# A change to a kernel

A Trainium2 kernel in raw Bass. Each change is traced through the code before it is run; then its result is given, and at the end why.

## The inputs

From the reference program:

~~~python
D_MODEL = 1024
BATCH = 1
SEQ = 512
DEPTH = 1
HEAD_DIM = 64
A_HEADS = 6
A_BRANCHES = ((128, 1), (512, 4), (2048, 16))
B_HEADS = 4
B_KEY_DIM = 32
B_VAL_DIM = 64
B_GATE_RANK = 16
B_GATE_TAU = 16.0
B_CHUNK = 16
C_HEADS = 6
C_BLOCK = 256
C_TOPK = 3
C_QCHUNK = 16
REL_BUCKETS = 32
REL_MAX_DIST = 2048
D_FF = 4 * D_MODEL
EPS = 1e-6
NEG_INF = -1e30
A_WIDTH = A_HEADS * HEAD_DIM
B_QK = B_HEADS * B_KEY_DIM
B_WIDTH = B_HEADS * B_VAL_DIM
C_WIDTH = C_HEADS * HEAD_DIM
MIX_WIDTH = A_WIDTH + B_WIDTH + C_WIDTH
IN_SIZES = (A_WIDTH, A_WIDTH, A_WIDTH, B_QK, B_QK, B_WIDTH, B_WIDTH, B_GATE_RANK, C_WIDTH, C_WIDTH, C_WIDTH)
IN_WIDTH = sum(IN_SIZES)
DEPTH_2 = 2
CTX_LEN = 256
GRID_W = 64
FOURIER_GROUPS = 4
FOURIER_GD = 64
FOURIER_W = FOURIER_GROUPS * FOURIER_GD
ATT_HEADS = 8
ATT_KV_HEADS = 2
ATT_GROUP = ATT_HEADS // ATT_KV_HEADS
ATT_W = ATT_HEADS * HEAD_DIM
ATT_KV_W = ATT_KV_HEADS * HEAD_DIM
HG_HEADS = 4
HG_DK = 64
HG_DV = 64
HG_W = HG_HEADS * HG_DK
def setup_inputs(seed=0):
    out = dict(first_inputs(seed))
    for name, value in second_inputs(seed + 1).items():
        if name != "x":
            out[name + "_2"] = value
    return out
def setup_inputs(seed=0):
    import zlib
    import numpy as np
    out = dict(_drawn_inputs(seed))
    spreads = {}
    factors = {'norm1_w': 2.951,
     'gla_b_a': 3.081,
     'gla_norm_w': 6.65,
     'q_norm_2': 8.0,
     'k_norm_2': 8.0,
     'hg_norm_2': 7.691,
     'final_norm_2': 2.707}
    for name, (base, spread) in spreads.items():
        noise = np.random.default_rng([zlib.crc32(name.encode()), seed]).standard_normal(out[name].shape)
        drawn = base * np.exp(spread * noise) if base else spread * noise
        out[name] = __import__('jax').numpy.asarray(drawn.astype(out[name].dtype))
    for name, factor in factors.items():
        out[name] = (out[name] * factor).astype(out[name].dtype)
    return out
~~~

## The kernel

This version passes the check below. Parts that the changes do not touch are left out, as marked.

~~~python
import math
from contextlib import ExitStack
import numpy as np
import concourse.bass as bass
from concourse import mybir
F32 = mybir.dt.float32
F32R = mybir.dt.float32r
I32 = mybir.dt.int32
ALU = mybir.AluOpType
ACT = mybir.ActivationFunctionType
AX = mybir.AxisListType
P = 128
D = 1024
KT = D // P
SEQ = 512
CTX = 256
TOK = SEQ + CTX
# ... lines 18 to 21 left out
PW = 256
# ... lines 23 to 30 left out
LAYERS = 2
STRIP = 640
Z_FLOOR = -43.0
EXP_CAP = 85.0
SUB = 16
CH = 32
# ... lines 37 to 43 stand in the diff
    phases = {}
    def t_panel(w, col, cols, writer, tile, parts, row=0, kt=KT):
        return (w, row, kt, col, cols, [("T", m, writer, tile + m, parts) for m in range(cols // P)])
    def tok_panel(w, col, cols, out, tiles):
        return (w, 0, KT, col, cols, [("tok", t, "tok", out, None) for t in tiles])
# ... lines 49 to 86 left out
    return phases
def panel_places():
    places, size = {}, {}
    for name, panels in w_panels().items():
# ... lines 91 to 100 stand in the diff
             for (w, row, c0), (at, kt, ncol) in panel_places().items() if w == name]
    return np.concatenate(parts)
def blocks_kernel(nc, dram, out_t):
    phases = w_panels()
    places = panel_places()
    def panel_src(w, row, c0):
        o, kt, ncol = places[w, row, c0]
        return dram[w][o:o + P * kt * ncol].rearrange("(p k n) -> p k n", p=P, k=kt)
# ... lines 109 to 127 stand in the diff
        fence = ctx.enter_context(nc.sbuf_tensor("fence", [P, (nc.sbuf_usable_end - base) // 4 - 32], F32))
        del fence
        def put(name, shape, dt=F32, offset=None):
            size = 4 * math.prod(shape[1:])
            if offset is None:
                offset = at[0]
# ... lines 134 to 136 left out
        class Signal:
            def __init__(self, handle, base=0, tally=None):
                self.sem, self.base, self.tally = handle, base, [0] if tally is None else tally
            def at(self, n):
                return self.base + n
            def up(self):
                self.tally[0] += 1
                return self.tally[0]
        def sem(name):
            return Signal(ctx.enter_context(nc.semaphore(name)))
        x, _ = put("x", [P, KT, SEQ])
        xc, xc_at = put("xc", [P, KT, CTX])
        raw, raw_at = put("raw", [P, 3, KT, PW])
        w_hi, w_at = put("w_hi", [P, 2, KT, PW], F32R)
        w_lo, _ = put("w_lo", [P, 2, KT, PW], F32R)
        a_hi, hi_at = put("a_hi", [P, KT, TOK], F32R)
        a_lo, lo_at = put("a_lo", [P, KT, TOK], F32R)
        proj, proj_at = put("proj", [P, 17, TOK])
        tok_at = proj_at + 15 * TOK * 4
        tok2 = nc.alloc_sbuf_tensor_at("tok2", [P, NT, 384], F32, offset=tok_at)
        at[0] = proj_at + 54 * 1024
# ... lines 158 to 161 left out
        cols, _ = put("cols", [P, NCOLS])
        ident, _ = put("ident", [P, P])
        ones, _ = put("ones", [P, P])
        head_mean, _ = put("head_mean", [P, P])
        ones_r, _ = put("ones_r", [P, P], F32R)
# ... lines 167 to 174 stand in the diff
        s_at = at[0]
        assert s_at + 15 * 1024 <= nc.sbuf_usable_end, (s_at, nc.sbuf_usable_end)
        def over(name, shape, offset, dt=F32):
            assert offset + 4 * math.prod(shape[1:]) <= nc.sbuf_usable_end
            return nc.alloc_sbuf_tensor_at(name, shape, dt, offset=offset)
        K = 1024
        sq = over("sq", [P, 2, TOK], s_at)
        tmp = over("tmp", [P, 2, TOK], s_at + 6 * K)
        rstd = over("rstd", [P, TOK], s_at + 12 * K)
        pt = over("pt", [P, 2, 2, SEQ], s_at)
# ... lines 185 to 193 stand in the diff
        final_sq = [over(f"final_sq{k}", [P, SEQ], lo_at + (5 + k) * TOK * 4) for k in range(2)]
        final_root = over("final_root", [P, SEQ], s_at)
        roots, both_scales, eps_sq = small[:, 128:136], small[:, 136:144], small[:, 144:145]
        turned_ident = over("turned_ident", [P, P], s_at + 14 * K)
# ... lines 198 to 244 left out
        r_tmp = over("r_tmp", [P, SEQ], tok_at)
        r_cos = over("r_cos", [P, SEQ], tok_at + 2 * K)
        r_sin = over("r_sin", [P, SEQ], tok_at + 4 * K)
        turn = over("turn", [P, P], tok_at + 6 * K)
# ... lines 249 to 254 stand in the diff
        s_load = sem("constants_loaded")
        s_raw = [sem(f"raw_loaded{i}") for i in range(3)]
        s_four_tables = [sem(f"fourier_tables_loaded{l}") for l in range(LAYERS)]
# ... lines 258 to 270 stand in the diff
        s_out = sem("output_stored")
        s_end = {e: sem(f"stage_end_{e}") for e in ("pe", "act", "dve")}
        a_step = sem("act_step")
        v_step = sem("dve_step")
# ... lines 275 to 281 left out
        def stage_end(eng, name):
            stage_of[name] += 1
            eng.drain().then_inc(s_end[name].sem, 1)
            eng.wait_ge(s_end["pe"].sem, stage_of[name])
            eng.wait_ge(s_end["act"].sem, stage_of[name])
            eng.wait_ge(s_end["dve"].sem, stage_of[name])
        jobs = []
        for name in order:
            for i in where[name]:
                if stream[i][0] == "ada":
                    continue
                w, row, kt, c0, ncol, js = stream[i]
                for j in js:
                    jobs.append((i, j))
        ACT_WRITES = ("proj", "tok")
        third_of_in2 = {where[f"in2_{l}"][2]: l for l in range(LAYERS)}
        s_rope_tables = [sem(f"rotary_tables_loaded{l}") for l in range(LAYERS)]
# ... lines 299 to 305 stand in the diff
            job_of.setdefault(i, []).append(n)
            if j[2] in ACT_WRITES:
                n_act += 1
                freed.append((s_fa, n_act))
# ... lines 310 to 316 stand in the diff
                n_dve += 1
                freed.append((s_fd, n_dve))
        slot_of, before_in = [], []
# ... lines 320 to 343 left out
        def span(parts):
            return slice(SEQ if "x" not in parts else 0, TOK if "c" in parts else SEQ)
        block = ctx.enter_context(nc.Block())
        @block.sync
        def _(sp):
            sp.dma_start(cols[:], dram["cols"]).then_inc(s_cols.sem, 16)
            for c in range(X_CHUNKS):
                sp.dma_start(x[:, 2 * c:2 * c + 2, :], dram["x"][:, 2 * c:2 * c + 2, :]).then_inc(s_x[c].sem, 16)
            for n, panel in enumerate(stream):
                if n == 1:
# ... lines 354 to 363 stand in the diff
                    l = after_scans[n] - 1
                    sp.wait_ge(s_end["pe"].sem, 3 + 2 * l)
                    for dst, src in ((f_feat[:], dram["f_feat"]), (w_four[:], dram[f"w_four_{l}"].rearrange("(h p) n -> p h n", p=P)),
                                     (f_tab[:], dram["f_tab"]), (f_tab_c[:], dram["f_tab_c"])):
                        sp.dma_start(dst, src).then_inc(s_four_tables[l].sem, 16)
                    sp.wait_ge(s_free.sem, s_free.at(after_scans[n]))
                if n >= 3:
                    if stream[n - 3][0] == "ada":
                        sp.wait_ge(s_ada.sem, ada_rank[n - 3] + 1)
                    else:
# ... lines 374 to 380 stand in the diff
                    src = panel_src(w, row, c0)
                    sp.dma_start(raw[:, n % 3, 0:kt, 0:ncol], src).then_inc(s_raw[n % 3].sem, 16)
        N_CONST = 7
# ... lines 384 to 412 left out
        def local(stage, name):
            kind, i = stage
            if (kind, name) not in stage_sems:
                stage_sems[kind, name] = sem(f"{kind}_{name}")
            shared = stage_sems[kind, name]
            return Signal(shared.sem, sum(int(made(kind, j, name)) for j in range(i)), shared.tally)
# ... lines 419 to 433 left out
        def norm_square(a, st, parts, k):
# ... lines 435 to 439 left out
            for n, (src, own, dst, c) in enumerate(parts_of(parts)):
                end = n == len(parts) - 1
                tell = sqd if end else a_step
# ... lines 443 to 463 left out
        def norm_act(a, st, parts, vec, then=None):
# ... lines 465 to 490 left out
        def norm_dve(v, st, parts, vec):
            scaled, high, low = (local(st, s) for s in ("scaled", "high", "low"))
            root = local(st, "root")
            turns = [(n, part, k) for n, part in enumerate(parts_of(parts)) for k in range(KT)]
            def lower(n, part, k):
                src, own, dst, c = part
# ... lines 497 to 499 left out
                nc.vector.scalar_tensor_tensor(a_lo[:, k, dst], tmp[:, k % 2, dst], vec(k, c)[1],
                                                    a_hi[:, k, dst].bitcast(F32), ALU.add, ALU.subtract).then_inc(low.sem, 1)
                v.wait_ge(low.sem, low.up())
            for m, (n, part, k) in enumerate(turns):
                src, own, dst, c = part
                v.wait_ge(root.sem, root.at(n + 1))
                nc.vector.scalar_tensor_tensor(tmp[:, k % 2, dst], src[:, k, own], vec(k, c)[0],
                                                    rstd[:, dst], ALU.mult, ALU.mult).then_inc(scaled.sem, 1)
# ... lines 508 to 511 left out
        def final_dve(v, st, name):
            root = local(st, "root")
            v.wait_ge(root.sem, root.at(1))
            for k in range(KT):
                done = local(st, "done") if st[0] == "norm" else v_step
                r = rstd if st[0] == "norm" else final_root
                nc.vector.scalar_tensor_tensor(x[:, k, :], x[:, k, :], col(name, k), r[:, 0:SEQ],
                                                    ALU.mult, ALU.mult).then_inc(done.sem, 1)
# ... lines 520 to 538 left out
        def pass_tick(beside, n=1):
            for _ in range(n):
                if beside is not None:
                    next(beside, None)
# ... lines 543 to 549 stand in the diff
                m = rank[i]
                hi, lo = w_hi[:, m % 2], w_lo[:, m % 2]
                b_hi, b_lo = operand(i)
                p.wait_ge(s_lo.sem, m + 1)
                def product(n, k, only=None):
                    kind, idx, writer, tile, parts = jobs[n][1]
                    ps = slot(n)
# ... lines 557 to 568 left out
                    if k == kt - 1 and only in (None, last_part):
                        mm.then_inc(s_acc.sem, 1)
                    if only in (None, "x") and (kind == "T" or k % 4 == 3):
                        pass_tick(beside)
                def slot_free(n):
                    if before_in[n] is not None:
                        sem_, count_ = freed[before_in[n]]
# ... lines 576 to 607 left out
                else:
                    for n in job_of[i]:
                        slot_free(n)
                        for k in range(kt):
# ... lines 612 to 674 stand in the diff
            i = mains[m]
            w, row, kt, c0, ncol, _ = stream[i]
            a.wait_ge(s_raw[i % 3].sem, s_raw[i % 3].at(16 * (i // 3 + 1)))
            if m >= 2:
                if job_of[mains[m - 2]][-1] + 1 > 0:
                    a.wait_ge(s_acc.sem, s_acc.at(job_of[mains[m - 2]][-1] + 1))
            nc.scalar.activation(w_hi[:, m % 2, 0:kt, 0:ncol], raw[:, i % 3, 0:kt, 0:ncol], ACT.Copy).then_inc(s_hi.sem, 1)
            a.wait_ge(s_hi.sem, s_hi.up())
        later_split = [rank[where[name][0]] for name in ("out1", "out2_0", "out2_1")]
        def gemm_act(a, name, norms=(), beside=None, context=None):
            first_block = name == "in1"
            if name.startswith("out"):
# ... lines 687 to 693 stand in the diff
                ncol = stream[i][4]
                for n in job_of[i]:
                    kind, idx, writer, tile, parts = jobs[n][1]
                    ps = slot(n)
                    pass_tick(beside, KT if kind == "T" else 2)
                    if norms and writer.startswith("resid"):
                        if tile == 0 and not name.startswith("out"):
                            nc.scalar.preload_act_table_set("natural_log_exp_and_others")
                        if name != "ff1_1":
                            a.wait_ge(freed[n][0].sem, freed[n][1])
                        for norm in norms:
# ... lines 705 to 713 stand in the diff
                        if first_block and (tile < 3 or 11 <= tile < 14):
                            scale = HD ** -0.5
                        if first_block and tile == 6:
                            scale = 32 ** -0.5
                        gate = tile in ((8, 9) if first_block else (13, 14))
                        nc.scalar.activation(dst, ps[:, span(parts)], ACT.Silu if gate else ACT.Copy, scale=scale).then_inc(s_fa.sem, 1)
# ... lines 720 to 722 left out
                    elif writer == "tok":
                        dst = (tok1 if first_block else tok2)[:, idx, tile:tile + ncol]
                        nc.scalar.activation(dst, ps[:, 0:ncol], ACT.Copy).then_inc(s_fa.sem, 1)
                        a.wait_ge(s_fa.sem, s_fa.up())
                    elif writer == "gate":
                        if hid_count(n) > 0:
# ... lines 729 to 737 stand in the diff
                run(beside)
        hid_index = {}
        silu_index = {}
        for n, (i, j) in enumerate(jobs):
            if j[2] in ("relu2", "up"):
                hid_index[n] = len(hid_index)
            if j[2] == "gate":
# ... lines 745 to 751 stand in the diff
                if late is not None and (i is None or stream[i][0] == "ada"):
                    ada_dve(v, late)
                    late = None
                if i is None:
                    break
                if stream[i][0] == "ada":
                    late = i
                if stream[i][0] == "ada":
                    continue
                for n in job_of[i]:
                    kind, idx, writer, tile, parts = jobs[n][1]
                    if writer in ACT_WRITES or writer == "gate":
                        continue
                    if writer.startswith("resid") and tile >= 2:
                        for norm in norms:
                            norm_add(v, *norm, tile - 1)
                    v.wait_ge(s_acc.sem, s_acc.at(n + 1))
                    ps = slot(n)
                    pp = parts_of(parts)
                    sp_ = span(parts)
                    if writer.startswith("resid"):
                        for q, (dst, own, src, c) in enumerate(pp):
                            tell = s_fd if q == len(pp) - 1 else v_step
                            if writer == "resid":
                                nc.vector.tensor_tensor(dst[:, tile, own], ps[:, src], dst[:, tile, own], ALU.add).then_inc(tell.sem, 1)
                                v.wait_ge(tell.sem, tell.up())
                            else:
                                o = (16 if writer == "resid_a" else 40) + tile
                                nc.vector.scalar_tensor_tensor(dst[:, tile, own], ps[:, src], mods[:, l, o, c:c + 1],
                                                                    dst[:, tile, own], ALU.mult, ALU.add).then_inc(tell.sem, 1)
                                v.wait_ge(tell.sem, tell.up())
# ... lines 783 to 794 stand in the diff
                        v.wait_ge(s_relu.sem, s_relu.up())
                    v.wait_ge(s_hhi.sem, s_hhi.at(h + 1))
                    nc.vector.tensor_tensor(hid_lo[:, tile, sp_], tmp[:, h % 2, sp_],
                                                 hid_hi[:, tile, sp_].bitcast(F32), ALU.subtract).then_inc(low.sem, 1)
                    v.wait_ge(low.sem, low.up())
# ... lines 800 to 910 left out
        def att_pe(p, st, plan, end=1.0):
# ... lines 912 to 922 left out
            def scores(u):
# ... lines 924 to 932 left out
                ps = scores_ps(plan, u)
# ... lines 934 to 938 left out
            def turned(s):
# ... lines 940 to 952 left out
                for h in range(2):
                    ps = turned_ps(2 * s + h)
# ... lines 955 to 984 left out
            def sums(g):
# ... lines 986 to 993 left out
                for part in range(1 if causal else 2):
                    for h in range(2):
                        src = acc(plan, g, h) if part == 0 else pt[:, s % 2, h, :]
# ... lines 997 to 1018 left out
        def att_dve(v, st, plan, end=1.0):
# ... lines 1020 to 1022 left out
            def maximum(u):
# ... lines 1024 to 1028 left out
                ps = scores_ps(plan, u)
# ... lines 1030 to 1040 left out
            for s in range(att_ticks(plan)):
# ... lines 1042 to 1046 left out
                late = 1 if causal else 3
# ... lines 1048 to 1053 left out
        def att_pool(pool, st, plan, end=1.0):
# ... lines 1055 to 1067 left out
            def add(s):
# ... lines 1069 to 1094 left out
        def att_act(a, st, plan, end=1.0):
# ... lines 1096 to 1098 left out
            def strip(head):
                src = bass.AP(bias_dram, head * STRIP, [[1, P], [1, SEQ]])
# ... lines 1101 to 1201 left out
        def scan_dve(v, st, ss):
# ... lines 1203 to 1328 left out
            R = lambda n: local(("read", st[1]), n)
# ... lines 1330 to 1347 left out
        def scan_act(a, st, ss):
# ... lines 1349 to 1405 left out
            R = lambda n: local(("read", st[1]), n)
# ... lines 1407 to 1426 left out
        def scan_pe(p, st, ss):
# ... lines 1428 to 1430 left out
            def step(n, k):
# ... lines 1432 to 1436 left out
                if k == 6:
# ... lines 1438 to 1441 left out
                    order = [("cross", 0, CH), ("left", 0, SUB), ("right", SUB, CH)] if s.back else [("all", 0, CH), ("cross", SUB, CH)]
                    for what, lo, hi in order:
                        for t in range(s.n_out):
                            for j in range(4):
                                c0 = P * t + CH * j
# ... lines 1447 to 1481 left out
                if k == 10:
# ... lines 1483 to 1493 left out
                    def incoming(t, j, r, close):
                        o = (r // 2) * s.own // 4 + CH * t
                        c0 = P * t + CH * j
# ... lines 1497 to 1520 left out
            R = lambda n: local(("read", st[1]), n)
# ... lines 1522 to 1536 left out
        def mix_act(a, i):
            M = lambda n: local(("mix", i), n)
            for k in range(KT):
                src = mix_source(i, k)
                n = TOK if i == 1 else SEQ
                nc.scalar.activation(a_hi[:, k, 0:n], src, ACT.Copy).then_inc(M("high").sem, 1)
        def mix_dve(v, i):
            M = lambda n: local(("mix", i), n)
            for k in range(KT):
                src = mix_source(i, k)
                n = TOK if i == 1 else SEQ
                v.wait_ge(M("high").sem, M("high").at(k + 1))
                nc.vector.tensor_tensor(a_lo[:, k, 0:n], src, a_hi[:, k, 0:n].bitcast(F32), ALU.subtract).then_inc(M("low").sem, 1)
# ... lines 1550 to 1583 left out
                    mm.then_inc(S("feat").sem, 1)
# ... lines 1585 to 1615 left out
                    a.wait_ge(S("feat").sem, S("feat").at(t + 1))
# ... lines 1617 to 1640 left out
        def early_pe(p, l):
            S = lambda n: local(("early", l), n)
            plan = att2[l]
            for tick in range(early_ticks(l)):
# ... lines 1645 to 1667 left out
                if 0 <= u < len(plan["units"]) and not odd:
                    g, _, i, part = plan["units"][u]
# ... lines 1670 to 1721 left out
        def early_dve(v, l):
# ... lines 1723 to 1725 left out
            def maximum(u):
                g, _, i, part = plan["units"][u]
# ... lines 1728 to 1752 left out
                        gain = col("kn", l) if tile == 6 else qn_scaled[:, l:l + 1]
# ... lines 1754 to 1785 left out
        def _(pool):
            def split(i):
                w, row, kt, c0, ncol, _ = stream[i]
# ... lines 1789 to 1791 left out
                for piece in range(pieces):
                    ks = slice(piece * kt // pieces, (piece + 1) * kt // pieces)
                    tell = s_lo if piece == pieces - 1 else o_step
                    pool.tensor_tensor(w_lo[:, m % 2, ks, 0:ncol], raw[:, i % 3, ks, 0:ncol],
                                       w_hi[:, m % 2, ks, 0:ncol].bitcast(F32), ALU.subtract).then_inc(tell.sem, 1)
# ... lines 1797 to 1806 left out
        def _(p):
            p.wait_ge(s_setup.sem, 1)
# ... lines 1809 to 1820 left out
            for l in range(LAYERS):
# ... lines 1822 to 1826 left out
                for g in range(3):
                    gemm_pe(p, f"ff2_{l}_{g}", [(("norm", 5 + 2 * l), "xc" if l == 0 else "x")] if g == 2 else ())
            stage_end(p, "pe")
# ... lines 1830 to 1841 stand in the diff
            run(norm_act(a, ("norm", 0), "x", norm_plan("norm1")[1], "in1"))
            a.wait_ge(local(("setup", 0), "bias_out").sem, local(("setup", 0), "bias_out").at(2))
            act.dma_start(bias_dram[:, :], bias_row[:]).then_inc(s_load_bias.sem, 16)
            act.dma_start(turned_ident[:], dram["turned_ident"]).then_inc(s_turned_ident.sem, 16)
# ... lines 1846 to 1850 left out
            act.dma_start(xc[:], dram["xc"]).then_inc(local(("load", 0), "ctx").sem, 16)
            gemm_act(a, "out1", [(("norm", 1), "x")])
            run(norm_act(a, ("norm", 1), "x", norm_plan("norm2")[1], "ff1_0"))
            nc.scalar.activation(roots, cols[:, COLS["final1"][0]:COLS["final1"][0] + KT], ACT.Square).then_inc(a_step.sem, 1)
# ... lines 1855 to 1885 left out
        def _(dve):
# ... lines 1887 to 1892 left out
            v.wait_ge(v_step.sem, v_step.up())
            nc.vector.memset(lbs[:], 0.0).then_inc(v_step.sem, 1)
# ... lines 1895 to 1902 stand in the diff
            v.wait_ge(v_step.sem, v_step.up())
            v.wait_ge(s_cols.sem, s_cols.at(16))
            o = COLS["lb"][0]
            lbv = cols[:, o:o + 8].rearrange("p (d l h) -> p d l h", d=2, l=2)
            sg = small[:, 48:52].rearrange("p (d h) -> p d h", d=2)
            nc.vector.tensor_tensor(sg, lbv[:, :, 1, :], lbv[:, :, 0, :], ALU.subtract).then_inc(s_setup.sem, 1)
# ... lines 1909 to 1915 stand in the diff
            v.wait_ge(v_step.sem, v_step.up())
            for k in range(1, KT - 1):
# ... lines 1918 to 1921 left out
            for c in range(2):
                half = slice(c * STRIP // 2, (c + 1) * STRIP // 2)
                nc.vector.tensor_tensor(bias_row[:, half], PS[c][0:12, 512:512 + STRIP // 2], bias_add[:, half],
                                        ALU.add).then_inc(local(("setup", 0), "bias_out").sem, 1)
# ... lines 1926 to 1930 left out
            gemm_dve(v, "out1", norms=[(("norm", 1), "x")])
            norm_dve(v, ("norm", 1), "x", norm_plan("norm2")[1])
            nc.vector.memset(eps_sq, EPS * EPS).then_inc(v_step.sem, 1)
            v.wait_ge(v_step.sem, v_step.up())
            def plus_one(l, c0):
                w = mods[:, l, c0:c0 + 8, :]
                nc.vector.tensor_scalar(w, w, 1.0, None, ALU.add).then_inc(v_step.sem, 1)
                v.wait_ge(v_step.sem, v_step.up())
# ... lines 1939 to 1945 stand in the diff
                    v.wait_ge(v_step.sem, v_step.up())
# ... lines 1947 to 1957 stand in the diff
                branch(scan_dve(v, ("scan", 1 + l), scans[l]), other_dve(v, l))
                stage_end(v, "dve")
# ... lines 1960 to 2015 left out
def kernel(**inputs):
# ... lines 2017 to 2021 left out
    feat = lambda a: _np.asarray(a).reshape(-1, P).T
    per_head = lambda a: _np.tile(a.T, (2, 1))
    packed = {
        "norm1": feat(g["norm1_w"][0]), "norm2": feat(g["norm2_w"][0]), "final1": feat(g["final_norm_w"]),
        "final2": feat(g["final_norm_2"]), "gla_b": feat(g["gla_b_a"][0]), "gla_norm": feat(g["gla_norm_w"][0]),
# ... lines 2027 to 2033 stand in the diff
        "xc": g["ctx_2"][0].T.reshape(KT, P, CTX).transpose(1, 0, 2),
        "cols": _np.concatenate([packed[n] for n in COLS], 1),
        "rel": g["rel_bias"], "w_a2": g["gla_w_a2"][0], "w_in": g["w_in"][0], "w_out": g["w_out"][0],
        "w_ff1": g["w_ff1"][0], "w_ff2": g["w_ff2"][0],
# ... lines 2038 to 2046 stand in the diff
    dram = {n[3:]: nc.dram_tensor(n, a.shape, _mybir.dt.from_np(a.dtype), kind="ExternalInput").ap()
            for n, a in arrays.items()}
    out = nc.dram_tensor("out_t", (D, SEQ), _mybir.dt.float32, kind="ExternalOutput").ap()
# ... lines 2050 to 2052 left out
~~~

## The check

Each version is built for the chip and then run in the instruction-level simulator with its race detector on. The run must end, and the outputs must be finite and agree with the reference within bounds. A version can fail by a data race, a semaphore race, a deadlock, NaN or inf, wrong values, a read of memory that it has not written, or a refusal by the build. The simulator fills memory that was never written with NaN and refuses most reads of bytes that still belong to an earlier tile. The race detector takes semaphore waits and drains, with what follows from them, as order. Queue order serves between TensorE's matmuls and transposes, except in the row-tile case below; on another engine it does not order a compute instruction's write after an earlier compute instruction's read, whatever the distance. It also counts as data races, when nothing orders them, two engines on one PSUM bank and 32-partition quadrant, reads included; two matmuls from different row tiles of one tiling mode into one bank and quadrant; and two Pool instructions in which different Q7 cores both read or both write the same 16 partitions, the cores being counted from each operand's start partition. A wait on an engine's compute instruction covers its earlier compute instructions. Most reads of SBUF or PSUM bytes last written under another tensor's name are refused, padding included.

## Change 1, to the kernel above

~~~diff
--- before.py
+++ after.py
@@ -37,7 +37,7 @@
 LAG = 6
 COLS = {}
 for _name, _n in (("norm1", 8), ("norm2", 8), ("final1", 8), ("final2", 8), ("gla_b", 1), ("gla_norm", 2),
-                  ("qn", 2), ("kn", 2), ("hgn", 2), ("lb", 8), ("b_ada", 96), ("c", 16), ("sel", 8)):
+                  ("qn", 2), ("kn", 2), ("hgn", 2), ("lb", 8), ("b_ada", 96), ("sel", 8)):
     COLS[_name] = (sum(n for _, n in COLS.values()), _n)
 NCOLS = sum(n for _, n in COLS.values())
 def w_panels():
@@ -91,10 +91,10 @@
         for w, row, kt, c0, ncol, _ in panels:
             places[w, row, c0] = (size.get(w, 0), kt, ncol)
             size[w] = size.get(w, 0) + P * kt * ncol
-    for l in range(LAYERS):
-        for i in range(6 * D // PW):
-            places[f"w_ada_{l}", 0, i * PW] = (i * P * KT * PW, KT, PW)
     return places
+def lay_turned(a):
+    a = np.asarray(a)
+    return a.reshape(D, 6 * D // PW, PW // P, P).transpose(1, 3, 2, 0).reshape(-1)
 def lay_panels(name, a):
     a = np.asarray(a)
     parts = [a[row:row + kt * P, c0:c0 + ncol].reshape(kt, P, ncol).transpose(1, 0, 2).reshape(-1)
@@ -109,19 +109,21 @@
     order = list(phases)
     ada = [("ada", l, i) for l in range(LAYERS) for i in range(6 * D // PW)]
     stream, where, n_ada = [], {}, 0
-    ada_in_first = 12
+    ADA_BOTH = 32
+    ada_until = {"in1": 12, "out1": 16, "ff1_0": 24, "ff1_1": ADA_BOTH, "ff2_0_0": 44, "ff2_0_1": len(ada)}
     for name in order:
         where[name] = []
-        for panel in phases[name]:
+        for m, panel in enumerate(phases[name]):
             where[name].append(len(stream))
             stream.append(panel)
-            if n_ada < (ada_in_first if name == "in1" else len(ada)):
+            if n_ada < ada_until.get(name, 0) and (name, m) != ("in1", 0):
                 where[name].append(len(stream))
                 stream.append(ada[n_ada])
                 n_ada += 1
     mains = [i for i, s in enumerate(stream) if s[0] != "ada"]
     rank = {i: n for n, i in enumerate(mains)}
     ada_rank = {i: n for n, i in enumerate(i for i, s in enumerate(stream) if s[0] == "ada")}
+    name_of = {i: name for name in order for i in where[name]}
     with ExitStack() as ctx:
         base = nc.sbuf_base + (-nc.sbuf_base) % 64
         at = [base]
@@ -167,8 +169,7 @@
         masks, _ = put("masks", [P, 2, CH], I32)
         reset, _ = put("reset", [P, TOK])
         mods, _ = put("mods", [P, LAYERS, 48, 2])
-        silu_c = nc.alloc_sbuf_tensor_at("silu_c", [P, KT, 38], F32, offset=proj_at + 50 * 1024)
-        ada_rows = nc.alloc_sbuf_tensor_at("ada_rows", [P, PW], F32, offset=proj_at + 50 * 1024 + 1280)
+        c_rows = nc.alloc_sbuf_tensor_at("c_rows", [2 * KT, P], F32, offset=proj_at + 50 * 1024)
         small, _ = put("small", [P, 160])
         lbs, _ = put("lbs", [P, LAYERS, 2, 2, 2])
         zero, eps, one = small[:, 0:1], small[:, 1:2], small[:, 2:3]
@@ -185,9 +186,13 @@
         inverse = over("inverse", [P, SEQ], s_at + 8 * K)
         junk = over("junk", [P, SEQ], s_at + 10 * K)
         k_swap = over("k_swap", [P, TOK], s_at + 12 * K)
+        ada_products = over("ada_products", [P, 4, PW], s_at + 4 * K)
+        c_wide = over("c_wide", [P, KT, TOK], hi_at)
+        c_late = over("c_late", [P, D], proj_at + 48 * K)
+        ada_room = over("ada_room", [P, KT, TOK], proj_at + KT * TOK * 4)
         acc1 = over("acc1", [P, 2, SEQ], lo_at + 9 * K)
         acc2 = over("acc2", [P, 2, 2, SEQ], hi_at)
-        bdiag1 = [over("bdiag1_0", [P, 2, SEQ], w_at + 28 * K, F32R), over("bdiag1_1", [P, 2, SEQ], hi_at + 9 * K, F32R)]
+        bdiag1 = [over("bdiag1_0", [P, 2, SEQ], w_at + 28 * K, F32R), over("bdiag1_1", [P, 2, SEQ], lo_at + 13 * K, F32R)]
         shift = over("shift", [P, 4, SEQ], hi_at + 8 * K, F32R)
         strips = over("strips", [P, 4, SEQ], xc_at)
         final_sums = over("final_sums", [P, SEQ], lo_at + 7 * TOK * 4)
@@ -249,6 +254,7 @@
         swap = over("swap", [P, P], tok_at + 6 * K + 512)
         PS = [ctx.enter_context(nc.psum_tensor(f"PS{i}", [P, 1024], F32)) for i in range(4)]
         bias_dram = nc.dram_tensor("bias_dram", [12, STRIP], F32)
+        c_dram = nc.dram_tensor("c_dram", [2 * KT, P], F32)
         X_CHUNKS = KT // 2
         s_cols = sem("columns_loaded")
         s_x = [sem(f"x_loaded{c}") for c in range(X_CHUNKS)]
@@ -258,13 +264,17 @@
         s_hi = sem("w_hi_ready")
         s_lo = sem("w_lo_ready")
         s_ada = sem("ada_panel_used")
-        s_adar = sem("ada_rows_copied")
-        s_adac = sem("ada_columns_turned")
-        s_adao = sem("ada_columns_out")
+        s_c = sem("c_rows_loaded")
+        s_c_silu = sem("c_rows_activated")
+        s_c_stored = sem("c_rows_stored")
+        s_c_wide = sem("c_on_all_partitions")
+        s_c_late = sem("c_loaded_again")
         s_acc = sem("tile_accumulated")
         s_fa = sem("tile_out_by_act")
         s_fd = sem("tile_out_by_dve")
         s_relu = sem("hidden_computed")
+        s_rect = sem("hidden_rectified")
+        s_sqr = sem("hidden_squared")
         s_hhi = sem("hidden_hi")
         s_setup = sem("setup_by_dve")
         s_setup_a = sem("setup_by_act")
@@ -299,7 +309,7 @@
         after_scans = {where[f"out2_{l}"][0]: l + 1 for l in range(LAYERS)}
         s_free = sem("scan_room_free")
         job_of = {}
-        n_act = n_dve = n_hid = n_silu = 0
+        n_act = n_dve = n_hid = n_silu = n_rect = 0
         s_silu = sem("gate_activated")
         freed = []
         for n, (i, j) in enumerate(jobs):
@@ -310,7 +320,10 @@
             elif j[2] == "gate":
                 n_silu += 1
                 freed.append((s_silu, n_silu))
-            elif j[2] in ("relu2", "up"):
+            elif j[2] == "relu2":
+                n_rect += 1
+                freed.append((s_rect, n_rect))
+            elif j[2] == "up":
                 n_hid += 1
                 freed.append((s_relu, n_hid))
             else:
@@ -354,10 +367,19 @@
                     for dst, name in ((onehot, "onehot"), (rel, "rel"), (bias_add, "bias_add"), (ident, "ident"),
                                       (head_mean, "head_mean"), (masks, "masks"), (reset, "reset")):
                         sp.dma_start(dst[:], dram[name]).then_inc(s_load.sem, 16)
+                if panel[0] == "ada" and ada_rank[n] == 0:
+                    sp.wait_ge(s_c_stored.sem, s_c_stored.at(16))
+                    for c in range(2):
+                        sp.dma_start(c_wide[:, 4 * c:4 * c + 4, SEQ:TOK], bass.AP(c_dram, c * D, [[0, P], [PW, 4], [1, PW]])).then_inc(s_c_wide.sem, 16)
+                if panel[0] == "ada" and ada_rank[n] == ADA_BOTH:
+                    for e in ("pe", "act", "dve"):
+                        sp.wait_ge(s_end[e].sem, 4)
+                    sp.dma_start(c_late[:], bass.AP(c_dram, 0, [[0, P], [1, D]])).then_inc(s_c_late.sem, 16)
                 if n in third_of_in2:
                     l = third_of_in2[n]
                     sp.wait_ge(s_acc.sem, s_acc.at(job_of[where[f"in2_{l}"][0]][0]))
-                    sp.wait_ge(s_adac.sem, s_adac.at(len(ada) // 4))
+                    if l == 1:
+                        sp.wait_ge(s_ada.sem, s_ada.at(len(ada)))
                     for dst, src in ((r_cos[:], dram["cos"]), (r_sin[:], dram["sin"]), (turn[:], dram["turn"]), (swap[:], dram["swap"])):
                         sp.dma_start(dst, src).then_inc(s_rope_tables[l].sem, 16)
                 if n in after_scans:
@@ -374,7 +396,7 @@
                         sp.wait_ge(s_lo.sem, rank[n - 3] + 1)
                 if panel[0] == "ada":
                     _, l, i = panel
-                    src = panel_src(f"w_ada_{l}", 0, i * PW)
+                    src = dram[f"w_ada_{l}"][i * PW * D:(i + 1) * PW * D].rearrange("(p k n) -> p k n", p=P, k=KT)
                     sp.dma_start(raw[:, n % 3], src).then_inc(s_raw[n % 3].sem, 16)
                 else:
                     w, row, kt, c0, ncol, _ = panel
@@ -543,7 +565,6 @@
         def gemm_pe(p, name, norms=(), beside=None):
             for i in where[name]:
                 if stream[i][0] == "ada":
-                    ada_pe(p, i)
                     continue
                 p.wait_ge(s_raw[i % 3].sem, 16 * (i // 3 + 1))
                 w, row, kt, c0, ncol, _ = stream[i]
@@ -612,63 +633,26 @@
                             product(n, k)
             for norm in norms:
                 norm_pe(p, *norm)
-            if any(i in ada_rank for i in where[name]):
-                ada_end_pe(p, name)
             if beside is not None:
                 run(beside)
-        ADA_ROWS, ADA_COLS = PS[2][:, 512:512 + PW], PS[3][:, 512:528]
-        ada_left = [0]
-        def ada_turn(p, g):
-            o = COLS["sel"][0]
-            p.wait_ge(s_adar.sem, s_adar.at(g + 1))
-            if g >= 1:
-                p.wait_ge(s_adao.sem, s_adao.at(g))
+        def ada_dve(v, i):
+            n = ada_rank[i]
+            _, la, c0 = stream[i]
+            v.wait_ge(s_raw[i % 3].sem, s_raw[i % 3].at(16 * (i // 3 + 1)))
+            if n == 0:
+                v.wait_ge(s_c_wide.sem, s_c_wide.at(32))
+            if n == ADA_BOTH:
+                v.wait_ge(s_c_late.sem, s_c_late.at(16))
             for m in range(PW // P):
-                mm = p.matmul(ADA_COLS[:, 8 * m:8 * m + 8], ada_rows[:, m * P:(m + 1) * P], cols[:, o:o + 8],
-                              start=True, stop=True)
-            mm.then_inc(s_adac.sem, 1)
-        def ada_pe(p, i):
-            n = ada_rank[i]
-            g, q = divmod(n, 4)
-            if g > ada_left[0]:
-                ada_turn(p, g - 1)
-                ada_left[0] = g
-            p.wait_ge(s_raw[i % 3].sem, s_raw[i % 3].at(16 * (i // 3 + 1)))
-            if n == 0:
-                p.wait_ge(s_setup_a.sem, 1)
-            if g >= 1 and q == 0:
-                p.wait_ge(s_adar.sem, s_adar.at(g))
-            for k in range(KT):
-                j = k % 4
-                mm = p.matmul(ADA_ROWS[32 * j:32 * j + 32, :], silu_c[:, k, 6 - 2 * q:38 - 2 * q], raw[:, i % 3, k, :],
-                              start=q == 0 and k < 4, stop=q == 3 and k >= 4)
-            mm.then_inc(s_ada.sem, 1)
-        def ada_end_pe(p, name):
-            g = max(ada_rank[i] for i in where[name] if i in ada_rank) // 4
-            ada_turn(p, g)
-            ada_left[0] = g + 1
-        def ada_act(a, i):
-            g, q = divmod(ada_rank[i], 4)
-            if q < 3:
-                return
-            a.wait_ge(s_ada.sem, s_ada.at(4 * g + 4))
-            if g >= 1:
-                a.wait_ge(s_adac.sem, s_adac.at(g))
-            nc.scalar.activation(ada_rows[:], ADA_ROWS, ACT.Copy).then_inc(s_adar.sem, 1)
-        def ada_dve(v, i):
-            g, q = divmod(ada_rank[i], 4)
-            if q < 3:
-                return
-            _, la, c = stream[i]
-            v.wait_ge(s_adac.sem, s_adac.at(g + 1))
-            t = 2 * (c - 3)
-            o = COLS["b_ada"][0] + la * 48 + t
-            for m in range(2):
-                tell = s_adao if m == 1 else v_step
-                bias_ = cols[:, o:o + 8].rearrange("p (q m) -> p q m", m=2)[:, :, m:m + 1].to_broadcast([P, 4, 2])
-                nc.vector.tensor_tensor(mods[:, la, t:t + 8, :].rearrange("p (q m) c -> p q m c", m=2)[:, :, m, :],
-                                        ADA_COLS[:, 8 * m:8 * m + 8].rearrange("p (q c) -> p q c", c=2), bias_, ALU.add).then_inc(tell.sem, 1)
-                v.wait_ge(tell.sem, tell.up() if m == 0 else s_adao.at(g + 1))
+                w = raw[:, i % 3, 4 * m:4 * m + 4, :]
+                t = 2 * c0 + m
+                bias_ = cols[:, COLS["b_ada"][0] + la * 48 + t:COLS["b_ada"][0] + la * 48 + t + 1]
+                for c in ((1, 0) if n < ADA_BOTH else (0,)):
+                    vec = c_wide[:, 4 * c:4 * c + 4, SEQ:TOK] if n < ADA_BOTH else c_late.rearrange("p (k n) -> p k n", n=PW)
+                    products = w if c == 0 else ada_products[:] if name_of[i] == "in1" else ada_room[:, 0:4, SEQ:TOK]
+                    tell = s_ada if m == PW // P - 1 and c == 0 else v_step
+                    nc.vector.tensor_tensor_reduce(products, w, vec, 1.0, bias_, ALU.mult, ALU.add, mods[:, la, t, c:c + 1]).then_inc(tell.sem, 1)
+                    v.wait_ge(tell.sem, tell.up())
         def act_split(a, m):
             if m >= len(mains):
                 return
@@ -687,7 +671,6 @@
                 nc.scalar.preload_act_table_set("natural_log_exp_and_others")
             for i in where[name]:
                 if stream[i][0] == "ada":
-                    ada_act(a, i)
                     continue
                 if rank[i] + 1 not in later_split and not (i == where[name][0] and name in AFTER_NORM):
                     act_split(a, rank[i] + 1)
@@ -705,9 +688,8 @@
                             norm_square(a, *norm, tile)
                     if context is not None:
                         pass_tick(context, 1 if n == job_of[i][0] and i == where[name][0] else 0 if i == where[name][0] else KT)
-                    if writer in ("proj", "tok", "gate", "up"):
-                        if writer != "up":
-                            a.wait_ge(s_acc.sem, s_acc.at(n + 1))
+                    if writer in ("proj", "tok", "gate", "relu2"):
+                        a.wait_ge(s_acc.sem, s_acc.at(n + 1))
                     if writer == "proj":
                         dst = (proj1 if first_block else proj)[:, tile, span(parts)]
                         scale = 1.0
@@ -729,9 +711,19 @@
                             a.wait_ge(s_relu.sem, s_relu.at(hid_count(n)))
                         nc.scalar.activation(sq[:, tile % 2, span(parts)], ps[:, span(parts)], ACT.Silu).then_inc(s_silu.sem, 1)
                         a.wait_ge(s_silu.sem, s_silu.up())
+                    if writer == "relu2":
+                        h = hid_index[n]
+                        low = local(("hid", 0), "low")
+                        nc.scalar.activation(sq[:, h % 2, span(parts)], ps[:, span(parts)], ACT.Relu).then_inc(s_rect.sem, 1)
+                        a.wait_ge(s_rect.sem, s_rect.at(h + 1))
+                        if h >= 2:
+                            a.wait_ge(low.sem, low.at(h - 1))
+                        nc.scalar.activation(tmp[:, h % 2, span(parts)], sq[:, h % 2, span(parts)], ACT.Square).then_inc(s_sqr.sem, 1)
+                        a.wait_ge(s_sqr.sem, s_sqr.at(h + 1))
                     if writer in ("up", "relu2"):
                         h = hid_index[n]
-                        a.wait_ge(s_relu.sem, s_relu.at(h + 1))
+                        if writer == "up":
+                            a.wait_ge(s_relu.sem, s_relu.at(h - relu_base + 1))
                         nc.scalar.activation(hid_hi[:, tile, span(parts)], tmp[:, h % 2, span(parts)], ACT.Copy).then_inc(s_hhi.sem, 1)
                         a.wait_ge(s_hhi.sem, s_hhi.up())
             if beside is not None:
@@ -745,7 +737,7 @@
                 silu_index[n] = len(silu_index)
         relu_base = sum(1 for _, j in jobs if j[2] == "relu2")
         def hid_count(n):
-            return relu_base + max(0, silu_index[n] - 1)
+            return max(0, silu_index[n] - 1)
         def gemm_dve(v, name, l=0, norms=()):
             late = None
             for i in where[name] + [None]:
@@ -783,12 +775,7 @@
                         continue
                     h = hid_index[n]
                     low = local(("hid", 0), "low")
-                    if writer == "relu2":
-                        nc.vector.tensor_scalar(sq[:, 0, sp_], ps[:, sp_], 0.0, None, ALU.max).then_inc(v_step.sem, 1)
-                        v.wait_ge(v_step.sem, v_step.up())
-                        nc.vector.tensor_tensor(tmp[:, h % 2, sp_], sq[:, 0, sp_], sq[:, 0, sp_], ALU.mult).then_inc(s_relu.sem, 1)
-                        v.wait_ge(s_relu.sem, s_relu.up())
-                    else:
+                    if writer == "up":
                         if silu_index[n - 2] + 1 > 0:
                             v.wait_ge(s_silu.sem, s_silu.at(silu_index[n - 2] + 1))
                         nc.vector.tensor_tensor(tmp[:, h % 2, sp_], ps[:, sp_], sq[:, tile % 2, sp_], ALU.mult).then_inc(s_relu.sem, 1)
@@ -1830,12 +1817,12 @@
         @block.scalar
         def _(act):
             a = act
+            act.dma_start(c_rows[:], dram["c"]).then_inc(s_c.sem, 16)
             act.dma_start(w_a2[:], dram["w_a2"]).then_inc(s_wa2.sem, 16)
-            o = COLS["c"][0]
-            a.wait_ge(s_cols.sem, s_cols.at(16))
-            a.wait_ge(s_setup.sem, s_setup.at(1))
-            nc.scalar.activation(silu_c[:, :, 6:8], cols[:, o:o + 16].rearrange("p (k c) -> p k c", c=2), ACT.Silu).then_inc(s_setup_a.sem, 1)
-            a.wait_ge(s_setup_a.sem, s_setup_a.up())
+            a.wait_ge(s_c.sem, s_c.at(16))
+            nc.scalar.activation(c_rows[:], c_rows[:], ACT.Silu).then_inc(s_c_silu.sem, 1)
+            a.wait_ge(s_c_silu.sem, s_c_silu.at(1))
+            act.dma_start(c_dram[:, :], c_rows[:]).then_inc(s_c_stored.sem, 16)
             a.wait_ge(s_setup.sem, s_setup.at(2))
             nc.scalar.activation(small[:, 48:52], small[:, 48:52], ACT.Sigmoid).then_inc(s_setup_a.sem, 1)
             a.wait_ge(s_setup_a.sem, s_setup_a.up())
@@ -1895,8 +1882,6 @@
             v.wait_ge(v_step.sem, v_step.up())
             nc.vector.memset(lbs[:, :, :, :, 1:2], 1.0).then_inc(v_step.sem, 1)
             v.wait_ge(v_step.sem, v_step.up())
-            nc.vector.memset(silu_c[:], 0.0).then_inc(v_step.sem, 1)
-            v.wait_ge(v_step.sem, v_step.up())
             nc.vector.memset(ones[:], 1.0).then_inc(s_setup.sem, 1)
             v.wait_ge(s_setup.sem, s_setup.up())
             nc.vector.tensor_copy(ones_r[:], ones[:]).then_inc(v_step.sem, 1)
@@ -1909,7 +1894,7 @@
             v.wait_ge(s_setup.sem, s_setup.up())
             nc.vector.tensor_scalar(qn_scaled, cols[:, COLS["qn"][0]:COLS["qn"][0] + 2], HD ** -0.5, None, ALU.mult).then_inc(v_step.sem, 1)
             v.wait_ge(v_step.sem, v_step.up())
-            v.wait_ge(s_setup_a.sem, s_setup_a.at(2))
+            v.wait_ge(s_setup_a.sem, s_setup_a.at(1))
             nc.vector.tensor_copy(lbs[:, 1, :, :, 0], sg).then_inc(v_step.sem, 1)
             v.wait_ge(v_step.sem, v_step.up())
             nc.vector.tensor_scalar(lbs[:, 1, :, :, 1], sg, -1.0, 1.0, ALU.mult, ALU.add).then_inc(v_step.sem, 1)
@@ -1939,7 +1924,6 @@
             for g in range(4):
                 gemm_dve(v, f"ff1_{g}", norms=FF1_NORMS.get(g, ()))
                 if g == 1:
-                    v.wait_ge(s_adao.sem, s_adao.at(2))
                     plus_one(0, 8)
                     nc.vector.tensor_tensor(both_scales, mods[:, 0, 8:16, 0], cols[:, COLS["final1"][0]:COLS["final1"][0] + KT],
                                             ALU.mult).then_inc(v_step.sem, 1)
@@ -1947,11 +1931,12 @@
                     norm_dve(v, ("norm", 2), *norm_plan("mod_a", 0))
             for l in range(LAYERS):
                 norm_dve(v, ("norm", 3 + 2 * l), *norm_plan("mod_a" if l else "final_mod_a", l))
+                if l == 1:
+                    plus_one(1, 32)
                 if l == 0:
                     final_dve(v, ("final", 0), "final1")
-                    v.wait_ge(s_adao.sem, s_adao.at(len(ada) // 4))
-                    for layer, c0 in ((0, 32), (1, 8), (1, 32)):
-                        plus_one(layer, c0)
+                    plus_one(0, 32)
+                    plus_one(1, 8)
                 run(early_dve(v, l))
                 stage_end(v, "dve")
                 shift_dve(v, l)
@@ -2027,7 +2012,6 @@
         "qn": per_head(g["q_norm_2"]), "kn": per_head(g["k_norm_2"]), "hgn": per_head(g["hg_norm_2"]),
         "lb": feat(g["hg_lb_logits_2"]), "b_ada": feat(g["b_ada_2"]),
         "sel": _np.eye(32, dtype=_np.float32)[_np.arange(P) % 32, 0:8],
-        "c": _np.stack([feat(g["c_2"][0]), feat(g["c_ctx_2"])], 2).reshape(P, 16),
     }
     arrays = {
         "x": g["x"][0].T.reshape(KT, P, SEQ).transpose(1, 0, 2),
@@ -2038,9 +2022,11 @@
     }
     for l in range(LAYERS):
         arrays |= {f"w_in2_{l}": g["w_in_2"][l], f"w_out2_{l}": g["w_out_2"][l], f"w_gate_{l}": g["w_gate_2"][l],
-                   f"w_up_{l}": g["w_up_2"][l], f"w_down_{l}": g["w_down_2"][l], f"w_ada_{l}": g["w_ada_2"][l],
+                   f"w_up_{l}": g["w_up_2"][l], f"w_down_{l}": g["w_down_2"][l],
                    f"w_four_{l}": g["w_four_2"][l]}
     arrays |= {n: lay_panels(n, arrays[n]) for n in {w for w, _, _ in panel_places()}}
+    arrays |= {f"w_ada_{l}": lay_turned(g["w_ada_2"][l]) for l in range(LAYERS)}
+    arrays["c"] = _np.concatenate([g["c_2"][0].reshape(KT, P), g["c_ctx_2"].reshape(KT, P)])
     arrays |= constants()
     nc = _bacc.Bacc("TRN2", target_bir_lowering=False, num_devices=1)
     arrays = {f"in_{n}": _np.ascontiguousarray(a) for n, a in arrays.items()}
~~~

### Trace

1. Hunks in order.
 - `COLS` loses "c".
 - `panel_places` loses the ada panels; `lay_turned` lays them out transposed.
 - The stream gets `ADA_BOTH = 32`, `ada_until` and `name_of`.
 - `silu_c` and `ada_rows` go; `c_rows` takes proj_at+50K.
 - New overlays: `ada_products` (s_at+4K), `c_wide` (hi_at), `c_late` (proj_at+48K), `ada_room` (proj_at+24K). `bdiag1_1` moves to lo_at+13K.
 - `c_dram` and semaphores `s_c*`, `s_rect`, `s_sqr` are added; the three adar/adac/adao semaphores go.
 - relu2 slots are freed by `s_rect`.
 - SP loads `c_wide` and `c_late`; the rotary wait changes.
 - The PE and ACT ada code goes; `ada_dve` uses `tensor_tensor_reduce`.
 - ACT does Relu and Square; `hid_count` and the use of `relu_base` change.
 - ACT start-up, the `s_setup_a` count and the places of `plus_one` change; host arrays follow.

2. Layout. `lay_turned` gives [24, 128, 2, 1024]. One panel is PW*D = 262144 elements, read as p=128, k=8, n=256, so partition p holds m*1024+d. `raw[:, i % 3, 4*m:4*m+4, :]` is therefore all 1024 inputs of output column i*256+m*128+p, and `t = 2 * c0 + m` is its feature block. The bias column la*48+t agrees with `feat`. `c_dram` holds `c_2` at 0..1023 and `c_ctx_2` at 1024..2047; offset `c * D` with [4][256] matches. The arithmetic is right.

3. Stream. in1 has 13 panels for width 3088; skipping its first gives 12 ada panels. out1's four give 16. The limits 24, 32, 44 and 48 follow if the later phases have eight, eight and twelve-or-more panels; `w_panels` is partly left out. Can SP stall on a raw slot? Panel n waits for `ada_rank[n - 3] + 1`; DVE runs a late ada panel at the next ada or the phase end, mostly one main later. Each panel increments `s_ada` once, at m=1, c=0. The ring advances.

4. Vector of c. ACT loads `c_rows`, waits `s_c` 16, applies Silu, waits `s_c_silu` 1 and stores to `c_dram`. SP waits `s_c_stored` 16 before reading. DVE waits `s_c_wide` 32, the total of both DMAs, which is the full count the Trainium skill on DMA engines requires. The removed `s_cols` wait on ACT is covered: `s_setup.at(2)` comes from DVE after DVE's own `s_cols` wait.

5. `c_wide` uses columns 512:768 of each `a_hi` row. Norms 0 and 1 and the first mix touch 0:512. Norm 2 may write the context columns, yet DVE runs `norm_dve(v, ("norm", 2), ...)` after `gemm_dve` of ff1_1, where n=31 ends. The high copy depends on DVE's `scaled`, so it is after the last read. `acc1` is lo_at+9K..13K and `bdiag1_1` 13K..17K: disjoint. Other early users of those bytes lie in lines left out.

6. Product outputs. In in1, `ada_products` covers s_at+4K..8K, meeting norm 0's `sq` and `tmp`; DVE passed `root` and the low halves, so their readers are done. `ada_room` is written only for c=1, n<32, after in1, at context columns. For n>=32 the output is `w` in place, and SP reloads raw only after `s_ada`.

7. `c_late` spans proj_at+48K..52K inside `tok2`. SP waits for count 4 of all stage ends. Layer 1's rotary tables overlap it, and `if l == 1: sp.wait_ge(s_ada.sem, s_ada.at(len(ada)))` guards them. The mix sources are left out. Layer 0's tables need no such wait, since `c_rows` was last read before `s_c_stored`.

8. relu2. ACT waits `s_acc` n+1, writes sq[h%2], signals `s_rect`, then waits `low.at(h - 1)` before overwriting tmp[h%2]; that count covers h-2. For h=0 and 1 the earlier norm reads of tmp precede through low → PE matmul → `s_acc`. DVE waits `s_hhi` h+1 before reading tmp. PE reuses the slot only after `s_rect`, and DVE no longer reads PSUM there. Does h=2 deadlock? It needs low 1, from DVE after hhi 1, which ACT has issued. It does not.

9. Gated phases. `s_relu` now counts only "up", waited at `h - relu_base + 1`. `hid_count` is max(0, silu_index-1); gate 2 waits 1, which is the reader of sq two tiles back. The counts agree.

10. `mods` coverage. The loop is `for c in ((1, 0) if n < ADA_BOTH else (0,))`. Layer 1 starts at n=24, so n=32 is c0=8, t=16. Hence `mods[:, 1, 16:48, 1]` is never written by `ada_dve`. The replaced code wrote both columns, via `mods[:, la, t:t + 8, :]`.

11. Does anything read those bytes? For those bytes, t=16..47, layer 1 gates and norms appear to use only x, c=0. But `plus_one(1, 32)` runs for l=1, and its printed body is `w = mods[:, l, c0:c0 + 8, :]` followed by `tensor_scalar(w, w, 1.0, ...)`. The final `:` takes c=1 too. t=32..39 comes from n=40..43, all at or above 32. So eight values per partition are read without a writer. `plus_one(1, 8)` uses n=28..31, which write both, and layer 0 is complete.

12. Could `mods` be cleared elsewhere? It has its own `put` space. No hunk adds a memset, and none is printed. DVE lines 1887 to 1892 are left out and cannot be inspected; the earlier kernel had no need for such a memset, since it wrote all of `mods`.

13. Start-up count: ACT's sigmoid now makes `s_setup_a` 1, matching `s_setup_a.at(1)`. `cols` is smaller, so overlays move down slightly.

14. Weighing. The layout, semaphores and relu hand-over hold. The fault met on every schedule is `plus_one(1, 32)` consuming the unwritten context column. Memory never written holds NaN, and the add reads it, even though the final output may not use it. The expected report is a non-finite value at that instruction; its root is the unwritten read. What remains open is an unseen clear of `mods`.

Verdict before the run: it produces NaN or inf (chance of passing: 27 in 100).

### Result

The version deadlocked.

~~~text
DeadlockException: Deadlock detected!
simulate(): machine quiescent with 18 timeline(s) still parked — deadlock:
  core 0 I-16320: parked on SemWait { wait: SyncWait { sync_type: semaphore, id: 106, ant_name: Some("raw_loaded0"), wait_mode: sem_ge_imm, wait_value: Some(176), wait_reg: None }, receive_overhead_ns: 4 }
  core 0 I-19358: parked on SemWait { wait: SyncWait { sync_type: semaphore, id: 149, ant_name: Some("norm_squared"), wait_mode: sem_ge_imm, wait_value: Some(11), wait_reg: None }, receive_overhead_ns: 7 }
  core 0 I-233: parked on SemWait { wait: SyncWait { sync_type: semaphore, id: 113, ant_name: Some("ada_panel_used"), wait_mode: sem_ge_imm, wait_value: Some(13), wait_reg: None }, receive_overhead_ns: 0 }
  core 0 I-3142: parked on SemWait { wait: SyncWait { sync_type: semaphore, id: 106, ant_name: Some("raw_loaded0"), wait_mode: sem_ge_imm, wait_value: Some(176), wait_reg: None }, receive_overhead_ns: 12 }
  core 0 I-767: parked on SemWait { wait: SyncWait { sync_type: semaphore, id: 111, ant_name: Some("w_hi_ready"), wait_mode: sem_ge_imm, wait_value: Some(17), wait_reg: None }, receive_overhead_ns: 35 }
[cut]
~~~

## Trying a fix

The parked waits form a ring in out1. The numbers fit a stream with 14 panels in in1: index 27 is ada rank 12, index 30 is main rank 16. SP may load index 30 only after `ada_panel_used` 13. ACT, entering rank 15, calls `act_split(a, rank[i] + 1)` first and waits for `raw_loaded0` 176, which is index 30; `w_hi_ready` 17 follows from that. DVE is at tile 3 of rank 15, where `norm_add` of tile 2 needs `norm_squared` 8 + 3 = 11, which ACT issues only after that split. DVE holds ada rank 12 in `late` until index 29. PE formerly released the panel in stream order. The repair here runs `ada_dve` at the panel's own place; this also mends relu2 phases, where `s_hhi` closes the same ring. Step 11's unwritten column in `plus_one(1, 32)` is narrowed too.

~~~diff
--- before.py
+++ after.py
@@ -740,14 +740,7 @@
             return max(0, silu_index[n] - 1)
         def gemm_dve(v, name, l=0, norms=()):
-            late = None
-            for i in where[name] + [None]:
-                if late is not None and (i is None or stream[i][0] == "ada"):
-                    ada_dve(v, late)
-                    late = None
-                if i is None:
-                    break
+            for i in where[name]:
                 if stream[i][0] == "ada":
-                    late = i
-                if stream[i][0] == "ada":
+                    ada_dve(v, i)
                     continue
                 for n in job_of[i]:
@@ -1919,5 +1912,5 @@
             v.wait_ge(v_step.sem, v_step.up())
             def plus_one(l, c0):
-                w = mods[:, l, c0:c0 + 8, :]
+                w = mods[:, l, c0:c0 + 8, 0:1 if (l, c0) == (1, 32) else 2]
                 nc.vector.tensor_scalar(w, w, 1.0, None, ALU.add).then_inc(v_step.sem, 1)
                 v.wait_ge(v_step.sem, v_step.up())
~~~

DVE now releases ada rank 12 after rank 14's tiles and before it needs anything that ACT issues behind the split of rank 16, so SP can load index 30. The count of `s_ada` is unchanged. The context column of layer 1 scales is no longer read unwritten. The open risk is a race that the deadlock hid, in the overlays `c_late`, `ada_room` or `bdiag1_1`, whose other users are partly left out; this keeps the chance moderate. Chance of passing: 72 in 100.

The patched version passed the check.

The run confirms that the ring is gone and shows no race or bad value in the simulator; the patched version was not run on a chip. It cures the fault by moving a release, and gives up only the postponement of ada panels behind later main panels' tiles. The `norm_add` wait was stated as fact, but its lines are left out. No run tested the `plus_one` hunk alone.

## Why change 1 failed

A load ring advances only if the release of a slot depends on nothing that waits for a load queued behind that release. The rule comes from the printed waits. Before the change PE released ada panels through `ada_pe(p, i)` at their own place, so DVE's `late` delayed only the copy into `mods`. The Trainium skill on debugging hangs lists unsatisfiable semaphore waits as a cause, so a chip would hang too.

The trace in hindsight. Step 3 went wrong. It saw that DVE runs a late panel "one main later" and closed with "The ring advances", having counted increments without following what DVE has to pass during that main. In `out1` one of those waits is left out, but the relu2 phases print theirs: `v.wait_ge(s_hhi.sem, s_hhi.at(h + 1))` stands before the postponed call, and ACT signals it only after `act_split(a, rank[i] + 1)`.

Its 13 main panels for in1 were inferred from the width; the message's numbers fit 14. Step 14's claim that the semaphores hold falls with step 3, and so does its claim for the relu hand-over: its buffer order stands, but its `s_hhi` wait closes the same ring in the relu2 phases. Its expected report of a non-finite value was wrong too, since the deadlock in `out1` stops the run before `plus_one(1, 32)`.

Steps 10 and 11 named a second suspect, the context column read by `plus_one(1, 32)`, for which no writer is printed. It lies after the deadlock, and the patched version narrows the slice in the same run that removes the deadlock, so no run shows what that read alone would do.

To carry over. When a consumer of a shared load ring is postponed past another panel's jobs, trace every wait in those jobs, and check that none depends on an engine that first needs the load held back by the postponed release.
